# Softmax minus one-hot: packed fp8 one-hot words in PSUM and SBUF, a fused scale-and-subtract on the Vector engine, and a simplified block schedule

A Trainium2 kernel in Tile, reviewed for correctness before it was run.

## The reference

~~~python
import numpy as np
def setup_inputs():
    batch, seq_len, vocab = 8, 1024, 8192
    logits = np.random.randn(batch, seq_len, vocab).astype(np.float32)
    labels = np.random.randint(0, vocab, (batch, seq_len)).astype(np.int32)
    return {
        "logits": logits,
        "labels": labels,
    }
def reference(logits: np.ndarray, labels: np.ndarray) -> np.ndarray:
    logits_max = np.max(logits, axis=-1, keepdims=True)
    exp_logits = np.exp(logits - logits_max)
    softmax = exp_logits / np.sum(exp_logits, axis=-1, keepdims=True)
    batch, seq_len, vocab = logits.shape
    one_hot = np.zeros_like(logits)
    batch_idx = np.arange(batch)[:, None]
    seq_idx = np.arange(seq_len)[None, :]
    one_hot[batch_idx, seq_idx, labels] = 1.0
    return (softmax - one_hot).astype(np.float32)
import numpy as _np_drawn
_drawn = setup_inputs
def setup_inputs():
    _np_drawn.random.seed(115843249)
    return _drawn()
~~~

## The kernel before

This version passed the check below.

~~~python
from contextlib import ExitStack
import concourse.bass as bass
import concourse.tile as tile
from concourse import mybir
from concourse._compat import with_exitstack
P = 128
G = 2
SLOTS = 3
LOADS = "r" * 7 + "w" * 22 + "rrr"
STORES = "rr" + "w" * 22 + "r" * 8
ORDER = "b" * 32
POOLED = 2048
@with_exitstack
def kernel_body(
    ctx: ExitStack,
    tc: tile.TileContext,
    logits: bass.AP,
    labels: bass.AP,
    out: bass.AP,
):
    nc = tc.nc
    fp32 = mybir.dt.float32
    i32 = mybir.dt.int32
    i16 = mybir.dt.int16
    Act = mybir.ActivationFunctionType
    Alu = mybir.AluOpType
    x_nv = logits.flatten_outer_dims()
    o_nv = out.flatten_outer_dims()
    N, V = x_nv.shape
    T = N // P
    B = T // G
    lab_bp = labels.rearrange("a b -> (a b)").rearrange("(b q) -> b q", q=G * P)
    x_b = x_nv.rearrange("(b p j) v -> b p j v", p=P, j=G)
    o_b = o_nv.rearrange("(b p j) v -> b p j v", p=P, j=G)
    const = ctx.enter_context(tc.tile_pool(name="const", bufs=1))
    psum = ctx.enter_context(tc.tile_pool(name="psum", bufs=1, space=bass.MemoryType.PSUM))
    X = const.tile([P, SLOTS, G, V], fp32)
    lab_raw = const.tile([B, G * P], labels.dtype)
    lab_f = X[:B, SLOTS - 1, G - 1, V // 2 : V // 2 + G * P].rearrange("b (j p) -> b j p", j=G)
    ident = const.tile([B, B], fp32)
    lab = const.tile([P, G, B], fp32)
    hot = const.tile([P, G, POOLED], mybir.dt.bfloat16)
    cols_pool = const.tile([P, POOLED], i16)
    m, s, r = (const.tile([P, T], fp32, name=n) for n in ("m", "s", "r"))
    iota = psum.tile([P, V], i16)
    lab_ps = iota[:].bitcast(fp32)[:, :T].rearrange("p (j b) -> p j b", j=G)
    with tc.tile_critical():
        sem = tc.alloc_semaphore
        got = [[sem(f"got{i}{q}") for q in range(2)] for i in range(SLOTS)]
        put = [[sem(f"put{i}{q}") for q in range(2)] for i in range(SLOTS)]
        lab_got, dve, act, pe, pool = (sem(n) for n in ("lab_got", "dve", "act", "pe", "pool"))
        count = {}
        def run(engine, waits, counter, method, **operands):
            waits = list(dict.fromkeys(waits))
            for w in waits[:-1]:
                engine.wait_ge(*w)
            instruction = getattr(engine, method)(**operands)
            for w in waits[-1:]:
                instruction._wait_ge(*w)
            step = 16 if method == "dma_start" else 1
            instruction.then_inc(counter, step)
            count[counter.name] = count.get(counter.name, 0) + step
            return counter, count[counter.name]
        w_raw = run(nc.scalar, [], lab_got, "dma_start", out=lab_raw[:], in_=lab_bp)
        w = run(nc.gpsimd, [], pool, "memset", ap=ident[:], constant=0.0)
        w_ident = run(
            nc.gpsimd, [w], pool, "affine_select",
            out=ident[:], in_=ident[:], compare_op=Alu.not_equal, fill=1.0,
            base=0, pattern=[[-1, B]], channel_multiplier=1,
        )
        made = X[:, SLOTS - 1, G - 1, :].bitcast(i16)[:, :V]
        w_made = run(
            nc.gpsimd, [], pool, "iota", out=made, pattern=[[1, V]], base=0, channel_multiplier=0
        )
        w_cols = run(
            nc.gpsimd, [], pool, "iota",
            out=cols_pool[:], pattern=[[1, POOLED]], base=V - POOLED, channel_multiplier=0,
        )
        step = mybir.dt.size(labels.dtype) // 4
        lab32 = lab_raw[:].bitcast(i32).rearrange("b (p j s) -> b j p s", j=G, s=step)
        w_lab = run(nc.vector, [w_raw], dve, "tensor_copy", out=lab_f, in_=lab32[:, :, :, 0])
        for j in range(G):
            w = run(
                nc.tensor, [w_ident, w_lab], pe, "transpose",
                out=lab_ps[:, j, :], in_=lab_f[:, j, :], identity=ident[:],
            )
        w_turned = run(nc.vector, [w], dve, "tensor_copy", out=lab[:], in_=lab_ps)
        w_iota = run(
            nc.vector, [w_turned, w_made], dve, "tensor_scalar",
            out=iota[:].bitcast(i32), in0=made.bitcast(i32), scalar1=0, scalar2=None, op0=Alu.bitwise_or,
        )
        every, rows = slice(0, P), slice(0, G)
        PIECES = {
            "r": [(every, slice(j, j + 1)) for j in range(G)],
            "h": [(slice(i, P, 2), rows) for i in range(2)],
            "w": [(every, rows)],
        }
        def meets(a, b):
            sets = [[set(range(*d.indices(n))) for d, n in zip(p, (P, G))] for p in (a, b)]
            return all(x & y for x, y in zip(*sets))
        loaded, stored, finished = {}, {}, []
        last_made = [((every, slice(G - 1, G)), w_iota)]
        def load(b):
            loaded[b] = []
            before = stored.get(b - SLOTS, last_made if b == SLOTS - 1 else [])
            for q, piece in enumerate(PIECES[LOADS[b]]):
                ps, js = piece
                free = [w for other, w in before if meets(piece, other)]
                w = run(
                    nc.sync, free, got[b % SLOTS][q], "dma_start",
                    out=X[ps, b % SLOTS, js, :], in_=x_b[b, ps, js, :],
                )
                loaded[b].append((piece, w))
        def store(t):
            b, j = divmod(t, G)
            stored.setdefault(b, [])
            for q, piece in enumerate(PIECES[STORES[b]]):
                ps, js = piece
                if js.stop != j + 1:
                    continue
                w = run(
                    nc.scalar, finished[t], put[b % SLOTS][q], "dma_start",
                    out=o_b[b, ps, js, :], in_=X[ps, b % SLOTS, js, :],
                )
                stored[b].append((piece, w))
        def row(t):
            return X[:, t // G % SLOTS, t % G, :]
        def arrivals(t):
            b, j = divmod(t, G)
            return [w for piece, w in loaded[b] if meets(piece, (every, slice(j, j + 1)))]
        maxima = {}
        def label(t):
            return lab[:, t % G, t // G : t // G + 1]
        def row_max(t):
            if t not in maxima:
                maxima[t] = run(
                    nc.vector, arrivals(t), dve, "tensor_reduce",
                    out=m[:, t : t + 1], in_=row(t), axis=mybir.AxisListType.X, op=Alu.max, negate=True,
                )
        last_pool = [w_cols, w_turned]
        def one_hot(t):
            last_pool[:] = [run(
                nc.gpsimd, last_pool, pool, "tensor_scalar",
                out=hot[:, t % G, :], in0=cols_pool[:], scalar1=label(t), scalar2=None, op0=Alu.is_equal,
            )]
        def scale_pool(t, w, c):
            x = row(t)[:, c]
            return run(
                nc.gpsimd, [w], pool, "tensor_scalar",
                out=x, in0=x, scalar1=r[:, t : t + 1], scalar2=None, op0=Alu.mult,
            )
        def subtract_pool(t, w, c):
            x = row(t)[:, c]
            last_pool[:] = [run(
                nc.gpsimd, last_pool + [w], pool, "tensor_tensor",
                out=x, in0=x, in1=hot[:, t % G, :], op=Alu.subtract,
            )]
            return last_pool[0]
        def row_exp(t):
            x = row(t)
            return run(
                nc.scalar, [maxima[t]], act, "activation",
                out=x, in_=x, func=Act.Exp, bias=m[:, t : t + 1], scale=1.0, accum_out=s[:, t : t + 1],
            )
        def row_recip(t, w):
            return run(nc.vector, [w], dve, "reciprocal", out=r[:, t : t + 1], in_=s[:, t : t + 1])
        def scale_act(t, w, c):
            x = row(t)[:, c]
            return run(
                nc.scalar, [w], act, "activation",
                out=x, in_=x, func=Act.Copy, bias=0.0, scale=r[:, t : t + 1],
            )
        def scale_dve(t, w, c):
            x = row(t)[:, c]
            return run(
                nc.vector, [w], dve, "tensor_scalar",
                out=x, in0=x, scalar1=r[:, t : t + 1], scalar2=None, op0=Alu.mult,
            )
        def subtract(t, w, c):
            x = row(t)[:, c]
            return run(
                nc.vector, [w], dve, "scalar_tensor_tensor",
                out=x, in0=iota[:, c], scalar=label(t), in1=x,
                op0=Alu.is_equal, op1=Alu.subtract, reverse1=True,
            )
        def by_row(t):
            w_sum = row_recip(t, row_exp(t))
            if (t + 1) // G in loaded:
                row_max(t + 1)
            if t > 0 and t - 1 not in issued:
                store(t - 1)
                issued.append(t - 1)
            n = 1 if t + 1 < T else 2
            cols = [slice(i * V // n, (i + 1) * V // n) for i in range(n)]
            scaled = [scale_act(t, w_sum, c) for c in cols]
            for c, w in zip(cols, scaled):
                w = subtract(t, w, c)
            finished.append([w])
        CUT = V - POOLED
        mine, pooled = slice(0, CUT), slice(CUT, V)
        def by_block(b):
            t, u = G * b, G * b + 1
            one_hot(t)
            one_hot(u)
            row_max(t)
            w_exp = row_exp(t)
            row_max(u)
            t_sum = row_recip(t, w_exp)
            w_exp = row_exp(u)
            w = scale_pool(t, t_sum, pooled)
            t_pool = subtract_pool(t, w, pooled)
            w = scale_dve(t, t_sum, mine)
            subtract(t, w, slice(0, CUT // 2))
            u_sum = row_recip(u, w_exp)
            finished.append([subtract(t, w, slice(CUT // 2, CUT)), t_pool])
            pieces = [slice(0, 2048), slice(2048, 4096), slice(4096, CUT)]
            scaled = [scale_act(u, u_sum, c) for c in [pieces[0], pooled] + pieces[1:]]
            u_pool = subtract_pool(u, scaled.pop(1), pooled)
            for c, w in zip(pieces, scaled):
                w = subtract(u, w, c)
            finished.append([w, u_pool])
            for i in (t, u):
                store(i)
                issued.append(i)
        issued = []
        for b in range(SLOTS):
            load(b)
        row_max(0)
        for b in range(B):
            if ORDER[b] == "b":
                if b and ORDER[b - 1] == "r" and G * b - 1 not in issued:
                    store(G * b - 1)
                    issued.append(G * b - 1)
                by_block(b)
            else:
                row_max(G * b)
                for t in range(G * b, G * b + G):
                    by_row(t)
            while len(loaded) < min(B, SLOTS + len(issued) // G):
                load(len(loaded))
        if T - 1 not in issued:
            store(T - 1)
        for b in range(B - SLOTS, B):
            for _, w in stored[b]:
                nc.scalar.wait_ge(*w)
_INS = ['logits', 'labels']
_OUTS = [((8, 1024, 8192), 'float32')]
def kernel(**inputs):
    import numpy as _np
    import concourse.bacc as _bacc
    import concourse.tile as _tile
    from concourse import mybir as _mybir
    from concourse.bass_utils import run_bass_kernel_spmd as _run
    nc = _bacc.Bacc("TRN2", target_bir_lowering=False, num_devices=1)
    arrays, args = {}, []
    for name in _INS:
        a = _np.ascontiguousarray(inputs[name])
        if a.dtype.kind in "iu":
            a = a.astype(_np.int64)
        arrays[f"in_{name}_dram"] = a
        args.append(nc.dram_tensor(f"in_{name}_dram", a.shape, _mybir.dt.from_np(a.dtype), kind="ExternalInput").ap())
    for i, (shape, dtype) in enumerate(_OUTS):
        dt = _mybir.dt.from_np(_np.dtype(dtype))
        args.append(nc.dram_tensor(f"out_{i}_dram", shape, dt, kind="ExternalOutput").ap())
    with _tile.TileContext(nc) as tc:
        kernel_body(tc, *args)
    r = _run(nc, [arrays], core_ids=[0])
    got = tuple(r.results[0][f"out_{i}_dram"] for i in range(len(_OUTS)))
    return got[0]
~~~

## The change

The kernel replaces the column-index compare with a one-hot row built four columns at a time. Each label is split into a word index `label >> 2` and a value `56 * 256**(label & 3)`, so one int32 `tensor_scalar` over a quarter of the columns writes bytes that read back as fp8 1.0 or 0. The Vector engine can then finish 6144 columns of a row in one `scalar_tensor_tensor` that multiplies by the reciprocal and subtracts the one-hot, while GpSimd handles the last 2048 columns with its own packed row. The unused per-row schedule is dropped, and each block is followed by the load that reuses its slot.

~~~diff
--- before.py
+++ after.py
@@ -7,10 +7,11 @@
 G = 2
 SLOTS = 3
 LOADS = "r" * 7 + "w" * 22 + "rrr"
 STORES = "rr" + "w" * 22 + "r" * 8
-ORDER = "b" * 32
 POOLED = 2048
+ONE = 56.0
+BYTE = mybir.dt.float8e4
 @with_exitstack
 def kernel_body(
     ctx: ExitStack,
     tc: tile.TileContext,
@@ -38,13 +39,16 @@
     lab_raw = const.tile([B, G * P], labels.dtype)
     lab_f = X[:B, SLOTS - 1, G - 1, V // 2 : V // 2 + G * P].rearrange("b (j p) -> b j p", j=G)
     ident = const.tile([B, B], fp32)
     lab = const.tile([P, G, B], fp32)
-    hot = const.tile([P, G, POOLED], mybir.dt.bfloat16)
-    cols_pool = const.tile([P, POOLED], i16)
+    hot_pool = const.tile([P, G, POOLED // 4], i32)
+    words = const.tile([P, V // 4], i16)
+    lab_i = const.tile([P, G, B], i32)
+    low = const.tile([P, G, B], i32)
+    place = const.tile([P, G, B], fp32)
     m, s, r = (const.tile([P, T], fp32, name=n) for n in ("m", "s", "r"))
-    iota = psum.tile([P, V], i16)
-    lab_ps = iota[:].bitcast(fp32)[:, :T].rearrange("p (j b) -> p j b", j=G)
+    hot = psum.tile([P, G, (V - POOLED) // 4], i32)
+    lab_ps = hot[:, 0, :T].bitcast(fp32).rearrange("p (j b) -> p j b", j=G)
     with tc.tile_critical():
         sem = tc.alloc_semaphore
         got = [[sem(f"got{i}{q}") for q in range(2)] for i in range(SLOTS)]
         put = [[sem(f"put{i}{q}") for q in range(2)] for i in range(SLOTS)]
@@ -67,15 +71,10 @@
             nc.gpsimd, [w], pool, "affine_select",
             out=ident[:], in_=ident[:], compare_op=Alu.not_equal, fill=1.0,
             base=0, pattern=[[-1, B]], channel_multiplier=1,
         )
-        made = X[:, SLOTS - 1, G - 1, :].bitcast(i16)[:, :V]
-        w_made = run(
-            nc.gpsimd, [], pool, "iota", out=made, pattern=[[1, V]], base=0, channel_multiplier=0
-        )
-        w_cols = run(
-            nc.gpsimd, [], pool, "iota",
-            out=cols_pool[:], pattern=[[1, POOLED]], base=V - POOLED, channel_multiplier=0,
+        w_words = run(
+            nc.gpsimd, [], pool, "iota", out=words[:], pattern=[[1, V // 4]], base=0, channel_multiplier=0
         )
         step = mybir.dt.size(labels.dtype) // 4
         lab32 = lab_raw[:].bitcast(i32).rearrange("b (p j s) -> b j p s", j=G, s=step)
         w_lab = run(nc.vector, [w_raw], dve, "tensor_copy", out=lab_f, in_=lab32[:, :, :, 0])
@@ -83,13 +82,21 @@
             w = run(
                 nc.tensor, [w_ident, w_lab], pe, "transpose",
                 out=lab_ps[:, j, :], in_=lab_f[:, j, :], identity=ident[:],
             )
-        w_turned = run(nc.vector, [w], dve, "tensor_copy", out=lab[:], in_=lab_ps)
-        w_iota = run(
-            nc.vector, [w_turned, w_made], dve, "tensor_scalar",
-            out=iota[:].bitcast(i32), in0=made.bitcast(i32), scalar1=0, scalar2=None, op0=Alu.bitwise_or,
-        )
+        w_turned = run(nc.vector, [w], dve, "tensor_copy", out=lab_i[:], in_=lab_ps)
+        def small(w, out, in0, scalar1, scalar2, op0, op1):
+            return run(
+                nc.vector, [w], dve, "tensor_scalar",
+                out=out[:], in0=in0[:], scalar1=scalar1, scalar2=scalar2, op0=op0, op1=op1,
+            )
+        w = small(w_turned, low, lab_i, 1, None, Alu.bitwise_and, Alu.bypass)
+        w = small(w, place, low, 255.0 * ONE, ONE, Alu.mult, Alu.add)
+        w = small(w, low, lab_i, 2, None, Alu.bitwise_and, Alu.bypass)
+        w = small(w, lab, low, 32767.5, 1.0, Alu.mult, Alu.add)
+        w = run(nc.vector, [w], dve, "tensor_tensor", out=place[:], in0=place[:], in1=lab[:], op=Alu.mult)
+        w = small(w, low, lab_i, 2, None, Alu.logical_shift_right, Alu.bypass)
+        w_lab = run(nc.vector, [w], dve, "tensor_copy", out=lab[:], in_=low[:])
         every, rows = slice(0, P), slice(0, G)
         PIECES = {
             "r": [(every, slice(j, j + 1)) for j in range(G)],
             "h": [(slice(i, P, 2), rows) for i in range(2)],
@@ -98,9 +105,9 @@
         def meets(a, b):
             sets = [[set(range(*d.indices(n))) for d, n in zip(p, (P, G))] for p in (a, b)]
             return all(x & y for x, y in zip(*sets))
         loaded, stored, finished = {}, {}, []
-        last_made = [((every, slice(G - 1, G)), w_iota)]
+        last_made = [((every, slice(G - 1, G)), w_turned)]
         def load(b):
             loaded[b] = []
             before = stored.get(b - SLOTS, last_made if b == SLOTS - 1 else [])
             for q, piece in enumerate(PIECES[LOADS[b]]):
@@ -136,27 +143,43 @@
                 maxima[t] = run(
                     nc.vector, arrivals(t), dve, "tensor_reduce",
                     out=m[:, t : t + 1], in_=row(t), axis=mybir.AxisListType.X, op=Alu.max, negate=True,
                 )
-        last_pool = [w_cols, w_turned]
-        def one_hot(t):
-            last_pool[:] = [run(
-                nc.gpsimd, last_pool, pool, "tensor_scalar",
-                out=hot[:, t % G, :], in0=cols_pool[:], scalar1=label(t), scalar2=None, op0=Alu.is_equal,
-            )]
-        def scale_pool(t, w, c):
-            x = row(t)[:, c]
+        last_pool = [w_words, w_lab]
+        PART = (V - POOLED) // 4
+        def one_hot(engine, counter, waits, t, out, c):
+            j, b = t % G, t // G
+            return run(
+                engine, waits, counter, "tensor_scalar",
+                out=out, in0=words[:, c], scalar1=lab[:, j, b : b + 1], scalar2=place[:, j, b : b + 1],
+                op0=Alu.is_equal, op1=Alu.mult,
+            )
+        def one_hot_pool(t):
+            last_pool[:] = [one_hot(nc.gpsimd, pool, last_pool, t, hot_pool[:, t % G, :], slice(PART, V // 4))]
+        def scale_pool(t, w):
+            x = row(t)[:, pooled]
             return run(
                 nc.gpsimd, [w], pool, "tensor_scalar",
                 out=x, in0=x, scalar1=r[:, t : t + 1], scalar2=None, op0=Alu.mult,
             )
-        def subtract_pool(t, w, c):
-            x = row(t)[:, c]
+        def subtract_pool(t, w):
+            x = row(t)[:, pooled]
             last_pool[:] = [run(
                 nc.gpsimd, last_pool + [w], pool, "tensor_tensor",
-                out=x, in0=x, in1=hot[:, t % G, :], op=Alu.subtract,
+                out=x, in0=x, in1=hot_pool[:, t % G, :].bitcast(BYTE), op=Alu.subtract,
             )]
             return last_pool[0]
+        used = {}
+        def one_hot_dve(t):
+            return one_hot(nc.vector, dve, used.get(t % G, [w_words, w_lab]), t, hot[:, t % G, :], slice(0, PART))
+        def finish_dve(t, waits):
+            x = row(t)[:, mine]
+            used[t % G] = [run(
+                nc.vector, waits, dve, "scalar_tensor_tensor",
+                out=x, in0=x, scalar=r[:, t : t + 1], in1=hot[:, t % G, :].bitcast(BYTE),
+                op0=Alu.mult, op1=Alu.subtract,
+            )]
+            return used[t % G][0]
         def row_exp(t):
             x = row(t)
             return run(
                 nc.scalar, [maxima[t]], act, "activation",
@@ -169,78 +192,34 @@
             return run(
                 nc.scalar, [w], act, "activation",
                 out=x, in_=x, func=Act.Copy, bias=0.0, scale=r[:, t : t + 1],
             )
-        def scale_dve(t, w, c):
-            x = row(t)[:, c]
-            return run(
-                nc.vector, [w], dve, "tensor_scalar",
-                out=x, in0=x, scalar1=r[:, t : t + 1], scalar2=None, op0=Alu.mult,
-            )
-        def subtract(t, w, c):
-            x = row(t)[:, c]
-            return run(
-                nc.vector, [w], dve, "scalar_tensor_tensor",
-                out=x, in0=iota[:, c], scalar=label(t), in1=x,
-                op0=Alu.is_equal, op1=Alu.subtract, reverse1=True,
-            )
-        def by_row(t):
-            w_sum = row_recip(t, row_exp(t))
-            if (t + 1) // G in loaded:
-                row_max(t + 1)
-            if t > 0 and t - 1 not in issued:
-                store(t - 1)
-                issued.append(t - 1)
-            n = 1 if t + 1 < T else 2
-            cols = [slice(i * V // n, (i + 1) * V // n) for i in range(n)]
-            scaled = [scale_act(t, w_sum, c) for c in cols]
-            for c, w in zip(cols, scaled):
-                w = subtract(t, w, c)
-            finished.append([w])
         CUT = V - POOLED
         mine, pooled = slice(0, CUT), slice(CUT, V)
         def by_block(b):
             t, u = G * b, G * b + 1
-            one_hot(t)
-            one_hot(u)
+            one_hot_pool(t)
+            one_hot_pool(u)
+            t_hot = one_hot_dve(t)
+            u_hot = one_hot_dve(u)
             row_max(t)
             w_exp = row_exp(t)
             row_max(u)
             t_sum = row_recip(t, w_exp)
             w_exp = row_exp(u)
-            w = scale_pool(t, t_sum, pooled)
-            t_pool = subtract_pool(t, w, pooled)
-            w = scale_dve(t, t_sum, mine)
-            subtract(t, w, slice(0, CUT // 2))
+            t_pool = subtract_pool(t, scale_pool(t, t_sum))
+            finished.append([finish_dve(t, [t_hot, t_sum]), t_pool])
             u_sum = row_recip(u, w_exp)
-            finished.append([subtract(t, w, slice(CUT // 2, CUT)), t_pool])
-            pieces = [slice(0, 2048), slice(2048, 4096), slice(4096, CUT)]
-            scaled = [scale_act(u, u_sum, c) for c in [pieces[0], pooled] + pieces[1:]]
-            u_pool = subtract_pool(u, scaled.pop(1), pooled)
-            for c, w in zip(pieces, scaled):
-                w = subtract(u, w, c)
-            finished.append([w, u_pool])
+            u_pool = subtract_pool(u, scale_act(u, u_sum, pooled))
+            finished.append([finish_dve(u, [u_hot, u_sum]), u_pool])
             for i in (t, u):
                 store(i)
-                issued.append(i)
-        issued = []
         for b in range(SLOTS):
             load(b)
-        row_max(0)
         for b in range(B):
-            if ORDER[b] == "b":
-                if b and ORDER[b - 1] == "r" and G * b - 1 not in issued:
-                    store(G * b - 1)
-                    issued.append(G * b - 1)
-                by_block(b)
-            else:
-                row_max(G * b)
-                for t in range(G * b, G * b + G):
-                    by_row(t)
-            while len(loaded) < min(B, SLOTS + len(issued) // G):
-                load(len(loaded))
-        if T - 1 not in issued:
-            store(T - 1)
+            by_block(b)
+            if b + SLOTS < B:
+                load(b + SLOTS)
         for b in range(B - SLOTS, B):
             for _, w in stored[b]:
                 nc.scalar.wait_ge(*w)
 _INS = ['logits', 'labels']
~~~

## The check

The check is the build for the chip, then a run in the instruction-level simulator with its race detector on. The run must end, and the outputs must be finite and agree with the reference within bounds. The ways it can end:

A. it passes
B. a data race: two accesses to the same memory (SBUF, PSUM or DRAM) that nothing orders, a PSUM bank conflict among them
C. a semaphore race: a wait that different increments can meet, or an increment or clear that is not ordered with a wait and can change what the wait sees
D. deadlock or hang: instructions wait on each other for ever, whether the build finds the cycle, the simulator stops, or the run times out
E. NaN or inf turns up in an output or on the way
F. wrong values: finite, but they differ from the reference by more than the check allows
G. a read of memory that was never written or still holds another tile's data, or an access out of bounds
H. the build refuses the kernel: no space, an operand or instruction that the hardware rules do not allow, or a check of the builder such as low-precision accumulation
I. the chip stops the program with an error

## The review, before the run

**Space.** `X` takes 196608 bytes per partition. The other SBUF tiles sum to about 12160 bytes (labels 2048, `ident` 128, `hot_pool` 4096, `words` 4096, four label tiles 1024, `m`/`s`/`r` 768). The old version used about 15488, so this fits. PSUM `hot` is 2 × 1536 × 4 = 12288 bytes, six banks, with each row covering three.

**Label arithmetic.** `place` is 56 or 14280 + 56 = 14336 from bit 0. It is multiplied by 1 or 2 × 32767.5 + 1 = 65536 from bit 1. The largest value is 56 × 2^24 = 939524096, which is exact in fp32 and below 2^31. Byte 56 is 0x38, which is 1.0 in e4m3. Little-endian byte k of word w is column 4w + k. Words 0–1535 cover columns 0–6143 and words 1536–2047 cover 6144–8191, matching `mine` and `pooled`.

**Setup chain.** `low` and `lab` are reused as scratch, but each `small` call waits on the previous `w`, so no write overtakes a read. The final `w_lab` is the last Vector count of setup, so waiting on it also covers `place`.

**PSUM `hot`.** TensorE writes bank 0 through `lab_ps`, and `w_turned` waits for the second transpose. The first `one_hot_dve` waits on `[w_words, w_lab]`, which is later. After that only VectorE touches PSUM, so there is no bank conflict. Rewriting row j waits on `used[t % G]`, the `finish_dve` that last read it. Every byte read was written, since PART × 4 = 6144.

**PSUM access rules.** Writes are int32, as the Trainium skill's "PSUM — Partial Sum Buffer" page requires, and that page allows reads of any dtype. `finish_dve` has only one PSUM tensor input. The old code already crossed banks in one instruction.

**`hot_pool`.** Writer and reader are both GpSimd. `subtract_pool` waits on `last_pool + [w]`, and the next block's `one_hot_pool` waits on the last subtract.

**`X` rows.** `finish_dve` waits on `t_sum`, whose reciprocal waited for `row_exp`. The GpSimd work and the ScalarE scale touch only `pooled`, so their columns are disjoint from `mine`. `finished[t]` holds both the Vector and Pool ends. A "w" store waits only on row u's pair, which suffices because both counters are monotonic and row t comes earlier on each.

**Slot reuse.** `load(b + SLOTS)` runs after `by_block(b)` has filled `stored[b]`, the same pairing as before. Slot 2 row 1 held `lab_f`. Its load waits on `w_turned`, which follows the transposes that read `lab_f`. `made` is gone, so nothing else lives there.

**Semaphores and deadlock.** Each compute counter has one incrementing engine. The Vector count ends near 266, lower than before. ScalarE stores wait on Vector and Pool work whose own waits need only earlier ScalarE instructions. Loads wait only on issued stores or, for the first load of slot 2 row 1, on `w_turned` from setup, so there is no cycle.

**Removed names.** `ORDER`, `issued`, `iota`, `cols_pool`, `by_row` and `subtract` have no remaining users. `mine` and `pooled` are bound before `by_block` is called.

**Numerics.** `(x * r) - hot` has the right operand order without `reverse1`. Word indices and labels are exact in the compare.

**Least trusted.** The integer immediates in `small(w_turned, low, lab_i, 1, None, Alu.bitwise_and, Alu.bypass)` and the shift by 2 must reach the lane as integer bits. The Trainium skill's "DVE: scalar operands, raw-bit mode, write accounting and state across instructions" page says raw-bit immediates are bit patterns. The old `bitwise_or` with 0 could not show which encoding is used. A float encoding of 1 would give wrong one-hots. Python ints on int32 operands make the integer encoding likely. The second doubt is whether the builder accepts an fp8 input to GpSimd `tensor_tensor` and an explicit `Alu.bypass`. Nothing seen forbids either.

Chances: A 83%, B 2%, C 1%, D 1%, E 1%, F 5%, G 1%, H 5%, I 1%.

Forecast: A.

## The result

The version passed the check.

## An earlier try

An earlier version of this change failed with a data race:

~~~text
RaceCondition: Single-core race (core 0)
WRITE(hot_73) without proper synchronization with prior op READ(hot_73) which is DVE instruction #17, but this WRITE is only synchronized with DVE instructions through #16.
Prior Instruction I-123 : DVE TensorScalarPtr wait:S[dve]>=16 out=[dt.float32@X_61_set+8192:[[49152, 128], [1, 6144]]] in=[dt.float32@X_61_set+8192:[[49152, 128], [1, 6144]], dt.float32@r_72_set+1:[[64, 128], [1, 1]], dt.float8e4@hot_73_set+6144:[[12288, 128], [1, 6144]]] op0=AluOpType.mult reverse0=False op1=AluOpType.subtract reverse1=False apply_transpose=False is_tensor_scalar_addr=False is_scalar_tensor_tensor=True is_tensor_tensor_scan=False negate_second_output=False  update:S[dve]++1
Current Instruction I-135 : DVE TensorScalarPtr wait:S[dve]>=9 out=[dt.int32@hot_73_set+1536:[[3072, 128], [1, 1536]]] in=[dt.int16@words_66_set:[[2048, 128], [1, 1536]], dt.float32@lab_64_set+33:[[64, 128], [1, 1]], dt.float32@place_69_set+33:[[64, 128], [1, 1]]] op0=AluOpType.is_equal reverse0=False op1=AluOpType.mult reverse1=False apply_transpose=False is_tensor_scalar_addr=False is_scalar_tensor_tensor=False is_tensor_tensor_scan=False negate_second_output=False  update:S[dve]++1
~~~

From that version to this one:

~~~diff
--- before.py
+++ after.py
@@ -168,15 +168,17 @@
                 out=x, in0=x, in1=hot_pool[:, t % G, :].bitcast(BYTE), op=Alu.subtract,
             )]
             return last_pool[0]
+        used = {}
         def one_hot_dve(t):
-            return one_hot(nc.vector, dve, [w_words, w_lab], t, hot[:, t % G, :], slice(0, PART))
+            return one_hot(nc.vector, dve, used.get(t % G, [w_words, w_lab]), t, hot[:, t % G, :], slice(0, PART))
         def finish_dve(t, waits):
             x = row(t)[:, mine]
-            return run(
+            used[t % G] = [run(
                 nc.vector, waits, dve, "scalar_tensor_tensor",
                 out=x, in0=x, scalar=r[:, t : t + 1], in1=hot[:, t % G, :].bitcast(BYTE),
                 op0=Alu.mult, op1=Alu.subtract,
-            )
+            )]
+            return used[t % G][0]
         def row_exp(t):
             x = row(t)
             return run(
~~~

## Why

The earlier try decides the riskiest place, which is the reuse of the PSUM tile `hot`.

**Counting Vector instructions.** Setup issues nine: the copy into `lab_f` (1), `w_turned` (2), the four `small` calls through `lab` (3 to 6), the `tensor_tensor` (7), the shift (8), and the final copy into `lab` (9). Each block then issues eight. In block 0 these are one-hot row 0 (10), one-hot row 1 (11), the two maxima (12, 13), reciprocal (14), `finish_dve(0)` (15), reciprocal (16) and `finish_dve(1)` (17). Block 1 opens with one-hots 18 (row 0) and 19 (row 1).

**What raced before.** The report names a read by DVE instruction #17 on `hot_73_set+6144`. That is byte 6144, the start of row 1. The racing write goes to `hot_73_set+1536`, the same place in int32 words, and its scalar is `lab_64_set+33`, which is `lab[:, 1, 1]`, so t = 3 and the instruction is number 19. It waited only for `S[dve]>=9`, the end of setup. The best ordering it inherited was the `S[dve]>=16` on number 17, which says nothing about 17 itself finishing. Issue order on one engine did not satisfy the detector.

Row 0 escaped in that version only because its last reader was number 15, and the wait for 16 already covered it.

**What orders it now.** `used[t % G]` holds the count of the last `finish_dve` on that row. `used.get(t % G, [w_words, w_lab])` makes number 19 wait for 17 and number 18 wait for 15. Later blocks repeat this with all counts eight higher. The first use of each row falls back to `[w_words, w_lab]`. Dropping `w_words` afterwards is harmless, because number 10 already waited for it on the same engine and `words` is never rewritten.

**`hot_pool`.** It has the same reuse pattern. `last_pool` holds the count of the latest one-hot or subtract, so the first new one-hot of a block waits for the last subtract. The diff from the earlier try did not touch this chain.

**Setup scratch.** `low` is written three times and `lab` twice. Every step waits on the step before it. The last is `w_lab`, count 9, which also covers `place` at 7. Waiting on an earlier `w` would let a reader meet scratch values (not run).

**Numbers.** `place` is 56 × 256^k. The largest value, 939524096, is exact in fp32 and fits int32. The byte 184, which is 56 with its top bit set, would exceed int32 at k = 3 (not run). The final copy into `lab` makes both pointer scalars fp32. The engine has one dtype register for the two, so passing `low` beside `place` would break that rule (not run). Building whole int32 words also keeps the PSUM write at four bytes. A byte-wide write would break the four-byte rule for Vector writes to PSUM (not run).

**`X`.** `finish_dve` covers `mine`, and GpSimd and the ScalarE scale cover `pooled`. Both start after the reciprocal, hence after the exponential. A store waits for both counters.

**Not settled.** The race stopped the earlier try, so no run shows whether its values would have been wrong. The bounds of the check are not printed. The pass shows that byte 56 read back as 1.0, and that the immediates 1 and 2 acted as integers, only as far as those bounds can tell.

## On a chip

The Trainium skill's "PSUM — Partial Sum Buffer" page allows four-byte Vector writes to PSUM and reads of any dtype there, which covers the int32 write and the fp8 read of `hot`. Nothing shown runs this kernel on a chip, so the fp8 input to GpSimd `tensor_tensor`, the integer immediates and the speed of the fused instruction remain open there.

## The review in hindsight

The forecast was right. The deciding step is "Rewriting row j waits on `used[t % G]`, the `finish_dve` that last read it." That is the ordering the earlier try lacked. The review looked for the wait although writer and reader sit on the same engine.

It closed the point by naming the line and did not work out counts. Numbering the instructions would have shown that row 1 depends on this wait (17 against an inherited 16), while row 0 was already covered by another.

Its least trusted place was the integer immediates of `small`. That doubt was reasonable, since the only bitwise immediate in the old kernel was 0, and the pass removes it for the simulator as far as the bounds reach. The final Vector count is 265, where the review says "near 266"; nothing depends on it.

## What to carry to other kernels

When a buffer that was written once becomes one that is rewritten every trip, the new compute write must come after a wait that covers the last reader of that slot, its own wait or one its engine has already met, even when writer and reader are on the same engine (there an explicit drain between the two compute instructions serves too). Where one compute engine alone raises the counter, number its instructions and compare the highest count waited for, by the write or earlier on its engine, with the count of that last reader. One slot may be covered by an unrelated wait while its neighbour is not, so do this for every slot.
